# A change to a kernel

A Trainium2 kernel in raw Bass. Each change is traced through the code before it is run; then its result is given, and at the end why.

## The inputs

From the reference program:

~~~python
D_MODEL = 1024
BATCH = 1
SEQ = 256
DEPTH = 2
MIX_WIDTH = D_MODEL
RWKV_WIDTH = MIX_WIDTH // 2
HEAD_SIZE = 64
RWKV_HEADS = RWKV_WIDTH // HEAD_SIZE
DECAY_LORA = 64
AAA_LORA = 64
MV_LORA = 32
GATE_LORA = 128
RWKV_COLS = 3 * RWKV_WIDTH + DECAY_LORA + AAA_LORA + GATE_LORA
POOL_WIDTH = MIX_WIDTH - RWKV_WIDTH
POOL_WINDOWS = (2, 4, 8, 16)
POOL_GROUP = POOL_WIDTH // len(POOL_WINDOWS)
IN_COLS = RWKV_COLS + POOL_WIDTH
GN_EPS = 64e-5
NORM_EPS = 1e-6
N_KEYS = 128
N_EXPERTS = N_KEYS * N_KEYS
PEER_HEADS = 8
PEER_QDIM = 256
PEER_HALF = PEER_QDIM // 2
PEER_TOPK = 16
TOK_BLOCK = 128
N_A_LAYERS = DEPTH // 2
N_B_LAYERS = DEPTH - N_A_LAYERS
D_RNN = D_MODEL
LRU_HEADS = 4
LRU_BLOCK = D_RNN // LRU_HEADS
CONV_WIDTH = 4
LRU_C = 8.0
MLA_HEADS = 16
QK_NOPE = 64
QK_ROPE = 32
V_HEAD = 64
Q_LORA = 384
KV_LORA = 256
ROPE_THETA = 10000.0
Q_BLOCK = 128
ATTN_SCALE = 1.0 / math.sqrt(QK_NOPE + QK_ROPE)
N_EXPERTS_2 = N_KEYS * N_KEYS
PEER_HALF_2 = PEER_QDIM // 2
def setup_inputs(seed=0):
    out = dict(first_inputs(seed))
    for name, value in second_inputs(seed + 1).items():
        if name != "x":
            out[name + "_2"] = value
    return out
def setup_inputs(seed=0):
    import zlib
    import numpy as np
    out = dict(_drawn_inputs(seed))
    spreads = {}
    factors = {'ln1_g': 4.77,
     'w_up': 5.05,
     'a0': 3.014,
     'a_up': 3.254,
     'vres_down': 5.455,
     'vres_mu': 6.845,
     'vres_v0': 5.183,
     'vres_up': 5.301,
     'k_k': 43.416,
     'k_a': 4.692,
     'r_k': 3.383,
     'lnx_g': 23.485,
     'lnx_b': 21.514,
     'pool_scale': 5.471,
     'ln2_g': 3.833,
     'lnf_g': 3.636,
     'norm_mix_g_2': 2.712,
     'norm_ffn_g_2': 3.09,
     'lru_ba_2': 8.0,
     'lru_bx_2': 5.598,
     'kv_ada_b_2': 5.929,
     'kv_norm_g_2': 8.0,
     'mla_kv_latent_g_2': 7.328,
     'mla_q_latent_g_2': 8.0,
     'final_g_2': 7.761}
    for name, (base, spread) in spreads.items():
        noise = np.random.default_rng([zlib.crc32(name.encode()), seed]).standard_normal(out[name].shape)
        drawn = base * np.exp(spread * noise) if base else spread * noise
        out[name] = __import__('jax').numpy.asarray(drawn.astype(out[name].dtype))
    for name, factor in factors.items():
        out[name] = (out[name] * factor).astype(out[name].dtype)
    return out
~~~

## The kernel

This version passes the check below. Parts that the changes do not touch are left out, as marked.

~~~python
from contextlib import ExitStack, contextmanager
import numpy as np
import concourse.bass as bass
from concourse import mybir
F32 = mybir.dt.float32
F32R = mybir.dt.float32r
U32 = mybir.dt.uint32
I32 = mybir.dt.int32
ALU = mybir.AluOpType
ACT = mybir.ActivationFunctionType
AX = mybir.AxisListType
P = 128
T = 256
D = 1024
DC = D // P
# ... lines 16 to 39 left out
for _l in range(4):
    _cols(f"ada_b{_l}", 48)
    _cols(f"mix_g{_l}", 8)
    _cols(f"ffn_g{_l}", 8)
# ... lines 44 to 50 left out
for _n in ("conv_b", "ba", "bx", "lam", "kv_g", "final_g"):
# ... lines 52 to 58 left out
SEGS = {}
FIRST = 16
ADA = {}
def _plan():
    n = w = 0
    for l in range(4):
        mix = [[("in0", 18), ("out0", 8)], [("in1", 19), ("out1", 8)],
               [("lgate", 8), ("lrec", 8), ("lout", 8)],
               [("dkv", 4), ("dq", 3), ("wo", 8)]][l]
# ... lines 68 to 70 left out
        for name, count in mix + [(f"q{l}", 16)]:
            SEGS[name] = (n, count, "w", w)
            n, w = n + count, w + count
        SEGS[f"u{l}"] = (n, KEYS, "u", l)
# ... lines 75 to 78 left out
        SEGS[f"v{l}"] = (n, KEYS, "v", l)
# ... lines 80 to 84 left out
for _name in SEGS:
    TAKEN[_name] = _e
    if _name[0] != "v":
        _e += SEGS[_name][1]
# ... lines 89 to 94 left out
SMALL = {"mix0": 64, "mix1": 128, "mix2": 144, "mix3": 224}
# ... lines 96 to 110 left out
def in_loops(eng, name, a, b, body):
    tiles_in_loops(eng, SEGS[name][0] + a, b - a, lambda n, j, k, i: body(n, j, k + a, i))
def tiles_in_loops(eng, first, count, body):
    k = 0
    while k < count and first + k < RAW:
        body(first + k, first + k, k, None)
        k += 1
    turns = (count - k) // 4
    if turns >= 2:
        with eng.Fori(0, turns) as i:
            for j in range(4):
                body(first + k + j + i * 4, first + k + j, k + j + i * 4, i)
        k += 4 * turns
    while k < count:
        body(first + k, first + k, k, None)
        k += 1
class Seen:
    def __init__(self, eng, chain):
        self.eng, self.chain_sem, self.base, self.here = eng, chain, {}, None
    def __call__(self, sem, k=1):
        if self.here is None:
            self.base[sem.name] = self.base.get(sem.name, 0) + k
            self.eng.wait_ge(sem, self.base[sem.name])
        else:
# ... lines 135 to 137 left out
            self.eng.wait_ge(sem, at if i is None else i * per[sem.name] + at)
    def skip(self, sem, k):
        if self.here is None:
# ... lines 141 to 158 left out
def build(nc, x_in_dram, w_tiles, u_tiles, v_tiles, params, consts, lora, lru_w, mla_w, mla_uv, keys_t, pool_inv,
          positions, out):
    with ExitStack() as ctx:
# ... lines 162 to 174 left out
        mods = sb("mods", [P, 48])
        mod_kv = sb("mod_kv", [P, 16])
# ... lines 177 to 184 left out
        def pcol(name):
            a, n = PCOLS[name]
            return par[:, a:a + n]
# ... lines 188 to 201 left out
        def act_slot(k, i):
            if i is None:
# ... lines 204 to 216 left out
        wide = carve([("w", (DC, T))])["w"]
# ... lines 218 to 360 left out
        def _(sp):
# ... lines 362 to 368 left out
            for name, (first, count, source, s0) in SEGS.items():
                def load(n, j, k, i, name=name, source=source, s0=s0):
                    if i is None and n < RAW:
# ... lines 372 to 382 left out
                if name == "in0":
                    for k in range(count):
# ... lines 385 to 390 left out
                for k in range(min(RAW, count)):
                    load(first + k, first + k, k, None)
                if count > RAW:
                    in_loops(sp, name, RAW, count, load)
            for c in range(DC):
                sp.wait_ge(fin, c + 1)
                sp.dma_start(out[:, c, :], wide[:, c, :]).then_inc(out_done, 16)
            sp.wait_ge(out_done, 16 * DC)
        @block.gpsimd
        def _(pool):
            seen = Seen(pool, chains["pool"])
            def pooling(l):
                pool.wait_ge(small_in, SMALL[f"mix{l}"])
# ... lines 404 to 438 left out
            def fetch_late(l):
                first, count = ADA[l]
                pool.wait_ge(gated, T // 4 * l)
                for t in range(count):
# ... lines 443 to 445 left out
            for l in range(4):
# ... lines 447 to 461 left out
                    a = ml_at("uq")
                    pool.dma_start(arena[:, a:a + 64 * P].rearrange("p (m k) -> p m k", k=P), mla_w).then_inc(small_in, 16)
                    pool.dma_start(ml["uv"], mla_uv).then_inc(small_in, 16)
                    pool.dma_start(ml["posi"].bitcast(I32), positions[0:1, :].broadcast_to([P, T])).then_inc(small_in, 16)
                    for tt in range(TT):
                        pool.dma_start(ml["posqi"][:, tt:tt + 1].bitcast(I32),
                                       positions[0:1, tt * P:(tt + 1) * P].rearrange("a p -> p a")).then_inc(small_in, 16)
                pool.wait_ge(h_split, DC * HSPLIT[f"ffn{l}"])
                pool.dma_start(tk["keys"], keys_t[l]).then_inc(keys_in, 16)
                if l < 3:
                    fetch_late(l + 1)
        @block.scalar
        def _(act):
            seen = Seen(act, chains["act"])
            def upper(n, j, i, name):
                turn = (j // RAW + 1 + FIRST // RAW) if i is None else i + (j // RAW + 1 + FIRST // RAW)
                act.wait_ge(loaded[j % RAW], turn * 16)
# ... lines 479 to 490 stand in the diff
                tiles_in_loops(act, first + 2, count - 2, step)
                for k in (count - 2, count - 1):
                    act.wait_ge(tile_used, first + k + 1)
                    take_out(k, (first + k) % 2).then_inc(taken, 1)
            def at(k):
                return bass.ds(k, 1) if not isinstance(k, int) else slice(k, k + 1)
            def norm():
                seen(ms_ready)
                act.activation(rinv_all, ms_all, ACT.Sqrt).then_inc(root, 1)
            def modulate(shift):
                for c in range(DC):
                    seen(normed)
                    act.activation(h_hi[:, c, :], wide[:, c, :], ACT.Identity, bias=shift[:, c:c + 1]).then_inc(h_up, 1)
            def split_upper(ready):
                for c in range(DC):
                    seen(ready)
                    act.copy(h_hi[:, c, :], wide[:, c, :]).then_inc(h_up, 1)
            def rwkv(l):
                rw = rk["rw"]
                project(f"in{l}", lambda k, b: act.copy(rk["z"][:, at(k), 1:], ps[:, b:b + 1, 0:T]))
                seen(shifted)
                act.activation(rw[0:64, 12, :], rw[0:64, 12, :], ACT.Tanh).then_inc(lora_in, 1)
                act.activation(rw[:, 13, :], rw[:, 13, :], ACT.Sigmoid).then_inc(lora_in, 1)
                seen(lora_mm)
                for g in range(G4):
                    lo, hi = ps[:, 2 + g // 2, (g % 2) * T:(g % 2 + 1) * T], ps[:, 4 + g // 2, (g % 2) * T:(g % 2 + 1) * T]
                    d = act.activation(rk["dec"][:, g, :], lo, ACT.Sigmoid, bias=pcol(f"w0{l}")[:, g:g + 1])
                    act.activation(rk["a"][:, g, :], hi, ACT.Sigmoid, bias=pcol(f"a0{l}")[:, g:g + 1])
                for g in range(G4):
                    ins = act.copy(rk["gate"][:, g, :], ps[:, 6 + g // 2, (g % 2) * T:(g % 2 + 1) * T])
                if l:
                    for g in range(G4):
                        ins = act.activation(rk["tmp"][:, g, :], ps[:, g // 2, (g % 2) * T:(g % 2 + 1) * T], ACT.Sigmoid,
                                             bias=pcol("vres_v0")[:, g:g + 1])
                seen.link(ins)
                act.activation(rk["dec"], rk["dec"], ACT.Exp, scale=-DECAY).then_inc(lora_out, 1)
                seen(hsum)
# ... lines 528 to 533 stand in the diff
                split_upper(mix_ready)
            def chunks(l):
                def out_of(name, k):
                    act.wait_ge(pe_blk, l * PAIR_STEPS + NTH[name, k] + 1)
                    act.copy(pair_at[k][name], pair_bank(NTH[name, k] % 8)).then_inc(blk_copied, 1)
                for name in ("At", "Bt", "Kt", "Vt", "Gm", "XA", "U0"):
                    out_of(name, 0)
# ... lines 541 to 550 stand in the diff
                    act.activation(lr["rg"][:, c, :], ps[:, bank, half], ACT.Sigmoid, bias=pcol("ba")[:, c:c + 1])
                    ins = act.activation(lr["ig"][:, c, :], ps[:, 4 + bank, half], ACT.Sigmoid,
                                         bias=pcol("bx")[:, c:c + 1])
                ins.then_inc(gates_out, 1)
                seen(la_ready)
                act.activation(lr["tau"], lr["la"], ACT.Tanh, scale=-1.0).then_inc(ea_ready, 1)
                act.activation(lr["a"], lr["la"], ACT.Exp).then_inc(ea_ready, 1)
                seen(beta_in)
                act.activation(lr["tau"], lr["tau"], ACT.Sqrt, scale=2.0).then_inc(beta, 1)
                split_upper(mix_ready)
# ... lines 561 to 567 stand in the diff
                act.activation(ml["sin"], ml["sin"], ACT.Sin).then_inc(trig, 1)
# ... lines 569 to 574 stand in the diff
                        seen(pt_mm)
                    s, p, st = (ml[n][:, h % 2] for n in ("s", "p", "st"))
                    for q in range(TT):
                        ins = act.activation(p[:, q, :], s[:, q, :], ACT.Exp, bias=st[:, q:q + 1],
# ... lines 579 to 585 stand in the diff
                    modulate(mod_kv[:, 0:8])
                else:
                    a = 0 if which.startswith("mix") else 24
                    modulate(mods[:, a:a + 8])
            def odd_hots(l):
                away = acc[:, :].rearrange("p (b q k) -> p b q k", b=2, q=4)
                n = T // 8
                def distances(m):
                    if m >= 2:
                        act.wait_ge(weighted, n * l + m - 1)
                    for q in range(4):
                        t = 8 * m + 4 + q
                        ins = act.activation(away[:, m % 2, q, :], iota, ACT.Abs, bias=sel[:, 1, t:t + 1], scale=-1.0)
                    ins.then_inc(away_done, 1)
                def weights(m):
                    act.wait_ge(away_done, n * l + m + 1)
                    if m:
                        act.wait_ge(gates_t, T // 4 * l + 2 * m)
                    for q in range(4):
                        t = 8 * m + 4 + q
                        ins = act.activation(oh2[:, 1, q, :], away[:, m % 2, q, :], ACT.Relu, bias=sel[:, 2, t:t + 1],
                                             scale=minus_w[:, 4 * m + q:4 * m + q + 1])
# ... lines 608 to 613 left out
            def peer(l):
# ... lines 615 to 621 left out
                first = SEGS[name][0]
                def gelu(k, i, b):
                    act.activation(act_slot(k, i), by_quads(ps[:, b, 0:T]), ACT.Gelu).then_inc(taken, 1)
                def step(n, j, k, i):
                    upper(n, j, i, name)
                    gelu(j - first - 2, i, j % 2)
                upper(first, first, None, name)
                upper(first + 1, first + 1, None, name)
# ... lines 630 to 640 left out
                in_loops(act, name, TK_SLOT + 2, KEYS, step)
                for k in (KEYS - 2, KEYS - 1):
                    act.wait_ge(tile_used, first + k + 1)
                    gelu(k, None, (first + k) % 2)
                odd_hots(l)
                name = f"v{l}"
                first = SEGS[name][0]
                act.wait_ge(gated, (T // 4) * (l + 1))
                def upper_gated(k, i, j):
                    act.copy(by_quads(wa_hi[:, j % 4, :]), act_slot(k, i)).then_inc(wah, 1)
                def step(n, j, k, i):
                    upper(n, j, i, name)
                    upper_gated(j - first + 1, i, j + 1)
                upper_gated(0, None, first)
                tiles_in_loops(act, first, KEYS - 1, step)
                upper(first + KEYS - 1, first + KEYS - 1, None, name)
            act.wait_ge(par_in, 32)
            act.activation(c_act[:, 0, :], pcol("c0"), ACT.Silu).then_inc(c_ready, 1)
# ... lines 659 to 674 stand in the diff
        @block.vector
        def _(dve):
            seen = Seen(dve, chains["dve"])
            link = seen.link
            tts, ts, stt, cp = dve.tensor_tensor, dve.tensor_scalar, dve.scalar_tensor_tensor, dve.tensor_copy
            def lower(n, j, name):
# ... lines 681 to 694 stand in the diff
                    lower(first + k, first + k, name)
                    take_out(k - 2, (first + k) % 2).then_inc(taken, 1)
                for k in (count - 2, count - 1):
                    dve.wait_ge(tile_used, first + k + 1)
                    take_out(k, (first + k) % 2).then_inc(taken, 1)
                dve.wait_ge(taken, TAKEN[name] + count)
            def add_bias(l, groups, bank):
                bias = pcol(f"ada_b{l}")
                a, b = 8 * groups[0], 8 * groups[-1] + 8
                if a == 48:
                    return tts(mod_kv[:, :], ps[:, bank, a:b], pcol("kv_ada_b"), ALU.add)
                return tts(mods[:, a:b], ps[:, bank, a:b], bias[:, a:b], ALU.add)
            def first_modulation(l):
                dve.wait_ge(row_turned, TURNED[l - 1] + 2)
                link(add_bias(l, FIRST_GROUPS[l], 5))
            def second_modulation(l):
                dve.wait_ge(row_turned, TURNED[l])
                add_bias(l, SECOND_GROUPS[l], 3).then_inc(mod_ready, 1)
            def fold_first(a, b):
                for k in range(a, b):
                    dve.wait_ge(loaded[k % RAW], 16 * (k // RAW + 1))
                    g, kc = divmod(k, 8)
                    into, c = first_accs[g], c_act[:, 0, kc:kc + 1]
                    if kc == 0:
                        link(ts(into, raw[:, k % RAW, :], c, None, ALU.mult), folded)
                    else:
                        link(stt(into, raw[:, k % RAW, :], c, into, ALU.mult, ALU.add), folded)
            def first_norm():
                dve.wait_ge(x_in, 16)
                square()
                dve.wait_ge(c_ready, 2)
                fold_first(0, 4)
                mean_square()
                fold_first(4, 7)
                inverse_root()
                fold_first(7, FIRST)
# ... lines 731 to 736 stand in the diff
                add_bias(0, SECOND_GROUPS[0], 0)
            def fold_mid(t):
                dve.wait_ge(mid_in[t % 4], 16 * (t // 4 + 1))
                g, kc = divmod(t, 8)
                into, c = first_accs[2 + g], c_act[:, 0, kc:kc + 1]
                if kc == 0:
                    link(ts(into, dve_bufs[t % 4], c, None, ALU.mult), mid_folded)
                else:
                    link(stt(into, dve_bufs[t % 4], c, into, ALU.mult, ALU.add), mid_folded)
            def fold_late(l, g, kc, i):
                at = 64 * (g if i is None else i) + 16 * (kc // 2 + 1) + (0 if i is None else 64 * g)
                dve.wait_ge(ada_in[kc % 2], FOLDS_BEFORE[l] * 8 + at)
                into = late_acc(g if i is None else i + g)
                c, buf = c_act[:, l // 2, kc:kc + 1], fold_bufs[kc % 2]
                if kc == 0:
                    ins = ts(into, buf, c, None, ALU.mult)
                else:
                    ins = stt(into, buf, c, into, ALU.mult, ALU.add)
# ... lines 755 to 762 stand in the diff
                for c in range(0, DC, 2):
                    tts(wide[:, c:c + 2, :], x[:, c:c + 2, :], x[:, c:c + 2, :], ALU.mult).then_inc(squares, 1)
            def mean_square():
                seen(sumsq)
                ts(ms_all, ps[:, 2, 0:T], 1.0 / D, EPS, ALU.mult, ALU.add).then_inc(ms_ready, 1)
            def inverse_root():
                seen(root)
                link(dve.reciprocal(rinv_all, rinv_all))
            def scaled_by(to, g, c, done):
                stt(to[:, c, :], x[:, c, :], g[:, c:c + 1], rinv_all, ALU.mult, ALU.mult).then_inc(done, 1)
            def modulated(shift):
                def lower_of(c):
                    seen(h_up)
                    stt(h_lo[:, c, :], wide[:, c, :], shift[:, c:c + 1], h_hi[:, c, :].bitcast(F32), ALU.add, ALU.subtract)\
                        .then_inc(h_split, 1)
                for c in range(DC):
                    scaled_by(wide, gain, c, normed)
                    if c >= 2:
# ... lines 781 to 789 stand in the diff
                for c in range(DC):
                    seen(h_up)
                    tts(h_lo[:, c, :], wide[:, c, :], h_hi[:, c, :].bitcast(F32), ALU.subtract).then_inc(h_split, 1)
            def rwkv(l):
                z, rw, kk, kp, a, v = rk["z"], rk["rw"], rk["kk"], rk["kp"], rk["a"], rk["rw"][:, 8:12, :]
                r, k, tmp, tmp2 = rw[:, 0:4, :], rw[:, 4:8, :], rk["tmp"], rk["d1"]
                name = f"in{l}"
                first, count = SEGS[name][:2]
# ... lines 798 to 804 stand in the diff
                    lowers(name)
                dve.wait_ge(taken, TAKEN[name] + count)
                link(tts(rw[:, 0:14, :], z[:, 0:14, 0:T], z[:, 0:14, 1:T + 1], ALU.subtract), z_free)
                if l:
                    link(tts(rw[:, 14, :], z[:, 18, 0:T], z[:, 18, 1:T + 1], ALU.subtract))
                for m in range(14 + l):
                    ins = stt(rw[:, m, :], rw[:, m, :], pcol(f"mu{l}")[:, m:m + 1], z[:, m + 4 * (m == 14), 1:],
                              ALU.mult, ALU.add)
                link(ins, shifted)
                if not l:
                    cp(v_first[:, :, :], v)
                for g in range(G4):
                    ins = ts(kk[:, g, :], k[:, g, :], pcol(f"k_k{l}")[:, g:g + 1], None, ALU.mult)
                link(ins)
                seen(lora_out)
                if l:
                    link(tts(v_first[:, :, :], v_first[:, :, :], v, ALU.subtract))
# ... lines 822 to 824 left out
                link(ts(gain[:, 0:4], pcol(f"k_a{l}"), -1.0, 1.0, ALU.mult, ALU.add))
                for g in range(G4):
                    ins = ts(kp[:, g, :], a[:, g, :], pcol(f"k_a{l}")[:, g:g + 1], gain[:, g:g + 1], ALU.mult, ALU.add)
# ... lines 828 to 847 left out
                for g in range(G4):
                    ins = ts(tmp[:, g, :], rk["R"][:, g, :], pcol(f"r_k{l}")[:, g:g + 1], None, ALU.mult)
# ... lines 850 to 903 left out
                for k in both:
                    added("Q", k, "Q", bc(eye))
                def new_state(c):
                    end = rk["Pc"][:, :, c * CH + CH - 1].unsqueeze(2).broadcast_to([P, G4, CH])
                    tts(states[:, c % 2], pair_bank(NTH["W", c // 2] % 8)[:, c % 2], end, ALU.mult)\
                        .then_inc(state_out, 1)
                def read_out(k):
                    cp(chunks_of(rk["y"], k), pair_bank(NTH["Y", k] % 8)).then_inc(state_out, 1)
                sums = l * PAIR_STEPS + NTH["W", 0]
                dve.wait_ge(pe_blk, sums + 1)
                new_state(0)
                dve.wait_ge(pe_blk, sums + 2)
                new_state(1)
                dve.wait_ge(pe_blk, sums + 3)
                read_out(0)
                dve.wait_ge(pe_blk, sums + 4)
                new_state(2)
# ... lines 921 to 926 stand in the diff
                tts(tmp, y, y, ALU.mult).then_inc(hsum_in, 1)
                seen(hsum)
                ts(halves(tmp), ps[:, 4:6, :], 1.0 / 64, GN_EPS, ALU.mult, ALU.add).then_inc(hsum_in, 1)
                seen(hroot)
                link(dve.reciprocal(tmp, tmp))
                link(tts(y, y, tmp, ALU.mult))
                for g in range(G4):
                    ins = ts(y[:, g, :], y[:, g, :], pcol(f"lnx_g{l}")[:, g:g + 1], pcol(f"lnx_b{l}")[:, g:g + 1],
                             ALU.mult, ALU.add)
                link(ins)
                link(tts(y, y, rk["bonus"], ALU.add))
                for g in range(G4):
                    tts(wide[:, g, :], y[:, g, :], rk["gate"][:, g, :], ALU.mult).then_inc(mix_ready, 1)
                seen(pool_mm)
                for g in range(G4):
                    ts(wide[:, 4 + g, :], ps[:, 6 + g // 2, (g % 2) * T:(g % 2 + 1) * T],
                             pcol(f"pool_scale{l}")[:, g:g + 1], None, ALU.mult).then_inc(mix_ready, 1)
                split_lower()
            def lru():
# ... lines 946 to 951 stand in the diff
                dve.wait_ge(taken, TAKEN["lrec"] + 8)
                w = lambda k, c: pcol("conv_w")[:, 8 * k + c:8 * k + c + 1]
                for c in range(DC):
                    ins = ts(xc[:, c, :], rp[:, c, 0:T], w(0, c), pcol("conv_b")[:, c:c + 1], ALU.mult, ALU.add)
                link(ins)
                for k in range(1, 4):
                    for c in range(DC):
                        ins = stt(xc[:, c, :], rp[:, c, k:k + T], w(k, c), xc[:, c, :], ALU.mult, ALU.add)
                    if k < 3:
                        link(ins)
                ins.then_inc(xc_ready, 1)
                link(ts(lr["sp"][:, 2, :], pcol("lam"), -1.0, 0.0, ALU.mult, ALU.max))
# ... lines 964 to 969 stand in the diff
                ins.then_inc(la_ready, 1)
                link(tts(lr["ig"], lr["ig"], xc, ALU.mult))
                seen(ea_ready)
                link(ts(lr["rg"], lr["tau"], 1.0, None, ALU.add))
                link(dve.reciprocal(lr["rg"], lr["rg"]))
                tts(lr["tau"], lr["tau"], lr["rg"], ALU.mult).then_inc(beta_in, 1)
                seen(beta)
                link(tts(lr["ig"], lr["ig"], lr["tau"], ALU.mult))
                seen(ea_ready)
                for c in range(DC):
                    ins = dve.tensor_tensor_scan(lr["hs"][:, c, :], lr["a"][:, c, :], lr["ig"][:, c, :], 0.0,
                                                 ALU.mult, ALU.add)
                    link(ins)
                    tts(wide[:, c, :], lr["gate"][:, c, :], lr["hs"][:, c, :], ALU.mult).then_inc(mix_ready, 1)
# ... lines 984 to 990 stand in the diff
                posf, ang, cos, sin, tmp = ml["posf"], ml["ang"], ml["cos"], ml["sin"], ml["tmp"]
                cp(ml["posq"], ml["posqi"].bitcast(I32))
                link(cp(posf, ml["posi"].bitcast(I32)))
                for tt in range(TT):
                    ins = ts(ml["mask"][:, tt, :], posf, ml["posq"][:, tt:tt + 1], None, ALU.is_le)
                link(ins)
                link(ts(ml["mbias"], ml["mask"], -1.0, -NEG, ALU.add, ALU.mult))
                link(ts(ang, posf, pcol("freq"), None, ALU.mult))
                MAGIC = 12582912.0
                C1, C2 = 6.28125, 0.0019350051879882812
                C3 = 2.0 * np.pi - C1 - C2
                for dst, quarter, add in ((sin, 0.0, 0.0), (cos, 0.25, float(np.pi / 2))):
                    link(ts(tmp[:, 0, :], ang, float(1 / (2 * np.pi)), quarter, ALU.mult, ALU.add))
                    link(ts(tmp[:, 1, :], tmp[:, 0, :], MAGIC, None, ALU.add))
                    link(ts(tmp[:, 1, :], tmp[:, 1, :], MAGIC, None, ALU.subtract))
                    link(stt(dst, tmp[:, 1, :], -C1, ang, ALU.mult, ALU.add))
                    link(stt(dst, tmp[:, 1, :], -C2, dst, ALU.mult, ALU.add))
# ... lines 1008 to 1012 left out
                link(ts(sin, sin, pcol("sign"), None, ALU.mult))
                for lat, n, g in (("ck", 2, "ckv_g"), ("cq", 3, "cq_g")):
# ... lines 1015 to 1019 left out
                    for c in range(n):
                        ins = stt(ml[lat][:, c, :], ml[lat][:, c, :], pcol(g)[:, c:c + 1], ml["rinv"], ALU.mult, ALU.mult)
# ... lines 1022 to 1043 left out
                def scaled(h):
                    s, st = ml["s"][:, h % 2], ml["st"][:, h % 2]
                    seen(sc_mm)
                    link(stt(s, ps[:, 2 + h % 2, :].rearrange("p (q k) -> p q k", q=2), ATT_SCALE, ml["mask"],
                             ALU.mult, ALU.mult))
                    link(tts(s, s, ml["mbias"], ALU.add))
                    link(dve.tensor_reduce(st[:, 4:6], s, AX.X, ALU.max))
                    ts(st[:, 0:2], st[:, 4:6], -1.0, None, ALU.mult).then_inc(sc_ready, 1)
                def weights(h):
                    p, st = ml["p"][:, h % 2], ml["st"][:, h % 2]
                    seen(exp_done)
                    link(dve.reciprocal(st[:, 6:8], st[:, 2:4]))
                    for q in range(TT):
                        ins = ts(p[:, q, :], p[:, q, :], st[:, 6 + q:7 + q], None, ALU.mult)
                    ins.then_inc(p_ready, 1)
                def turned(h):
                    seen(pt_mm)
                    cp(ml["pT"][:, h % 2].rearrange("p a t -> p (a t)"), ps[:, 4 + h % 2, :]).then_inc(pt_out, 1)
# ... lines 1062 to 1067 stand in the diff
                        scaled(h + 1)
                    weights(h)
                    if h >= 1:
                        turned(h - 1)
                    if h >= 3 and h % 2:
                        attended((h - 3) // 2)
                turned(AH - 1)
                attended(AH // 2 - 1)
                split_lower()
            def first8(src, other, val, idx):
                link(dve.max(val[:, 0:8], src))
                dve.max_index(idx[:, 0:8], val[:, 0:8], src)
                return dve.match_replace(other, val[:, 0:8], src, LOWEST)
            def next8(other, val, idx):
                link(dve.max(val[:, 8:16], other))
                return dve.max_index(idx[:, 8:16], val[:, 8:16], other)
            val, idx, idf, cs, ci = tk["val"], tk["idx"].bitcast(U32), tk["idf"], tk["cs"], tk["ci"].bitcast(U32)
            hat, hatu, e, eq = tk["hat"], tk["hatu"].bitcast(U32), tk["e"], tk["eq"]
# ... lines 1086 to 1101 left out
            def choose(l):
                name = f"u{l}"
                first = SEGS[name][0]
# ... lines 1105 to 1110 left out
                for tt in range(TT):
                    for k in range(STEPS):
                        lower(first + STEPS * tt + k, first + STEPS * tt + k, name)
# ... lines 1114 to 1145 left out
                for k in range(a, a + 4):
                    lower(first + k, first + k, name)
                sel_out(1)
                in_loops(dve, name, a + 4, KEYS, lambda n, j, k, i: lower(n, j, name))
# ... lines 1150 to 1180 left out
            def experts_out(l):
                name = f"v{l}"
                first = SEGS[name][0]
                g2 = mods[:, 40:48]
# ... lines 1185 to 1188 left out
                def step(n, j, k, i):
                    lower(n, j, name)
                    lower_gated(k + 1, j - first + 1, i, j + 1)
                lower_gated(0, 0, None, first)
                if l == 3:
                    tiles_in_loops(dve, first, KEYS - 1, step)
                else:
                    groups = ADA[l + 1][1] // 8
                    def steps(a, count, g, i):
                        for k in range(count):
                            s = a + k
                            if i is None:
# ... lines 1201 to 1208 left out
                    if groups == 6:
                        tiles_in_loops(dve, first + 96, KEYS - 1 - 96, lambda n, j, k, i: step(n, j, k + 96, i))
                    else:
                        steps(96, 16, 6, None)
                        steps(112, KEYS - 1 - 112, 7, None)
                lower(first + KEYS - 1, first + KEYS - 1, name)
                dve.wait_ge(tile_used, first + KEYS)
                for tt in range(TT):
                    for half in range(2):
                        ins = cp(sum_sb[:, tt, half * 512:(half + 1) * 512], ps[:, 2 + 2 * tt + half, :])
                ins.then_inc(moe_out, 1)
                for m in range(4):
                    seen(moe_t)
                    for c in range(2):
                        ins = stt(x[:, 2 * m + c, :], ps[:, [6, 7, 0, 1][m], c * T:(c + 1) * T], g2[:, 2 * m + c:2 * m + c + 1],
                                  x[:, 2 * m + c, :], ALU.mult, ALU.add)
                if l in (1, 3):
                    link(ins)
# ... lines 1227 to 1250 stand in the diff
                ins = experts_out(l)
                if l == 1:
                    statistics()
                    for c in range(DC):
                        scaled_by(x, pcol("lnf_g"), c, arena_free)
                    seen(arena_free, DC)
                elif l == 3:
                    statistics()
                    for c in range(DC):
                        scaled_by(wide, pcol("final_g"), c, fin)
                else:
                    link(ins, arena_free)
        @block.tensor
        def _(pe):
            seen = Seen(pe, None)
            mm = pe.matmul
            def products(name, a=0, b=None, fresh=False):
                first, count = SEGS[name][:2]
                def step(n, j, k, i, fresh=False):
                    pe.wait_ge(lo_done, n + 1)
                    if not (TAKEN[name] == 0 and i is None and k < 2):
# ... lines 1272 to 1275 left out
                    for c in range(DC):
                        if fresh:
# ... lines 1278 to 1286 left out
                elif fresh:
                    step(first, first, 0, None, True)
                    a = 1
                in_loops(pe, name, a, b or count, step)
# ... lines 1291 to 1295 left out
            def sum_squares(src, n):
                for c in range(n):
                    if n != DC:
                        if c == 0:
                            seen(squares)
                    elif c % 2 == 0:
                        seen(squares)
                    ins = mm(ps[:, 2, 0:T], ones, src[:, c, :], start=(c == 0), stop=(c == n - 1))
                ins.then_inc(sumsq, 1)
# ... lines 1305 to 1311 left out
            def rwkv(l):
                rw, lw = rk["rw"], rk["lora"]
                products(f"in{l}", fresh=True)
                pe.wait_ge(small_in, SMALL[f"mix{l}"])
# ... lines 1316 to 1437 left out
            def lru():
                products("lgate", fresh=True)
                products("lrec")
                pe.wait_ge(small_in, SMALL["mix2"])
                seen(xc_ready)
                pe.wait_ge(taken, TAKEN["lrec"] + 8)
# ... lines 1444 to 1452 left out
            def attention():
                products("dkv", fresh=True)
                products("dq", fresh=True)
                sum_squares(ml["sq"], 2)
                sum_squares(ml["sq"], 3)
                pe.wait_ge(small_in, SMALL["mix3"])
                seen(lat_in)
                pe.wait_ge(taken, TAKEN["dq"] + 3)
# ... lines 1461 to 1513 left out
            def peer(l):
                products(f"q{l}", fresh=True)
# ... lines 1516 to 1560 left out
                first = SEGS[f"v{l}"][0]
                def step(n, j, k, i):
# ... lines 1563 to 1565 left out
                    one, last = (i is None and k == 0), (i is None and k == KEYS - 1)
                    for tt in range(TT):
                        up = wa_hi[:, b, tt * P:(tt + 1) * P]
                        down = wa_lo[:, b, tt * P:(tt + 1) * P]
                        for half in range(2):
                            cols = slice(half * 512, (half + 1) * 512)
                            o = ps[:, 2 + 2 * tt + half, :]
                            mm(o, up, t_hi[:, j % SPL, cols], start=one, stop=False)
                            mm(o, up, t_lo[:, j % SPL, cols], start=False, stop=False)
                            ins = mm(o, down, t_hi[:, j % SPL, cols], start=False, stop=last)
                    ins.then_inc(tile_used, 1)
                step(first, first, 0, None)
                tiles_in_loops(pe, first + 1, KEYS - 1, lambda n, j, k, i: step(n, j, k + 1, i))
                seen(moe_out)
                for m in range(4):
                    for c in range(2):
                        for tt in range(TT):
                            ins = pe.transpose(ps[:, [6, 7, 0, 1][m], c * T + tt * P:c * T + (tt + 1) * P],
                                               sum_sb[:, tt, (2 * m + c) * P:(2 * m + c + 1) * P], ident)
                    ins.then_inc(moe_t, 1)
# ... lines 1586 to 1596 stand in the diff
                        column_sums(first_accs[g], 5, g)
                else:
                    for g in SECOND_GROUPS[l]:
                        column_sums(late_acc(g), 3, g)
                if l < 2:
                    rwkv(l)
                elif l == 2:
                    lru()
                else:
                    attention()
                products(("out0", "out1", "lout", "wo")[l], fresh=True)
                sum_squares(wide, DC)
                peer(l)
                if l % 2:
                    sum_squares(wide, DC)
def _by_chunk(a, n):
    a = np.asarray(a)
# ... lines 1614 to 1634 left out
def _layout(i):
# ... lines 1636 to 1642 left out
    for l in range(4):
        b = l // 2
        put(f"ada_b{l}", _by_chunk(i["ada_b_2" if b else "ada_b"][l % 2], 48))
        put(f"mix_g{l}", _by_chunk(i["norm_mix_g_2" if b else "ln1_g"][l % 2], 8))
        put(f"ffn_g{l}", _by_chunk(i["norm_ffn_g_2" if b else "ln2_g"][l % 2], 8))
# ... lines 1648 to 1661 left out
    put("kv_g", _by_chunk(i["kv_norm_g_2"], 8))
# ... lines 1663 to 1730 left out
~~~

## The check

Each version is built for the chip and then run in the instruction-level simulator with its race detector on. The run must end, and the outputs must be finite and agree with the reference within bounds. A version can fail by a data race, a semaphore race, a deadlock, NaN or inf, wrong values, a read of memory that it has not written, or a refusal by the build. The simulator fills memory that was never written with NaN and refuses most reads of bytes that still belong to an earlier tile.

## Change 1, to the kernel above

~~~diff
--- before.py
+++ after.py
@@ -479,12 +479,15 @@
                 if j >= SPL:
                     act.wait_ge(tile_used, n - SPL + 1)
                 act.copy(t_hi[:, j % SPL, :], raw[:, j % RAW, :]).then_inc(hi_done, 1)
+            def ahead(name):
+                first = SEGS[name][0]
+                upper(first, first, None, name)
+                upper(first + 1, first + 1, None, name)
             def uppers(name):
-                tiles_in_loops(act, *SEGS[name][:2], lambda n, j, k, i: upper(n, j, i, name))
+                first, count = SEGS[name][:2]
+                tiles_in_loops(act, first + 2, count - 2, lambda n, j, k, i: upper(n, j, i, name))
             def project(name, take_out):
                 first, count = SEGS[name][:2]
-                upper(first, first, None, name)
-                upper(first + 1, first + 1, None, name)
                 def step(n, j, k, i):
                     upper(n, j, i, name)
                     take_out(k, j % 2).then_inc(taken, 1)
@@ -528,6 +531,7 @@
                 act.activation(rk["tmp"].rearrange("p (b g) t -> p b (g t)", b=2), ps[:, 2:4, :], ACT.Sqrt)\
                     .then_inc(hroot, 1)
                 chunks(l)
+                ahead(f"out{l}")
                 seen(hsum_in, 4)
                 act.activation(rk["tmp"], rk["tmp"], ACT.Sqrt).then_inc(hroot, 1)
                 seen(hsum, 3)
@@ -541,10 +545,12 @@
                     out_of(name, 1)
             def lru():
                 project("lgate", lambda k, b: act.activation(lr["gate"][:, at(k), :], ps[:, b:b + 1, 0:T], ACT.Gelu))
+                ahead("lrec")
                 project("lrec", lambda k, b: act.copy(lr["rp"][:, at(k), 3:], ps[:, b:b + 1, 0:T]))
                 seen(sp_a)
                 seen.link(act.activation(lr["sp"][:, 1, :], lr["sp"][:, 0, :], ACT.Exp, scale=-1.0))
                 act.activation(lr["sp"][:, 1, :], lr["sp"][:, 1, :], ACT.Ln, bias=ones[:, 0:1]).then_inc(sp_b, 1)
+                ahead("lout")
                 seen(gates_mm)
                 for c in range(DC):
                     bank, half = c // 2, slice((c % 2) * T, (c % 2 + 1) * T)
@@ -561,7 +567,7 @@
             def attention():
                 project("dkv", lambda k, b: act.copy(
                     ml["ck"][:, k, :] if k < 2 else ml["krz"][:, k - 2, :], ps[:, b, 0:T]))
-                modulate_for("mix3")
+                modulate_for("mix3", "dq")
                 project("dq", lambda k, b: act.copy(ml["cq"][:, k, :], ps[:, b, 0:T]))
                 seen(ang_ready, 2)
                 act.activation(ml["cos"], ml["cos"], ACT.Sin)
@@ -569,6 +575,7 @@
                 for _ in range(2):
                     seen(ms_ready)
                     act.activation(ml["rinv"], ml["rinv"], ACT.Sqrt).then_inc(root, 1)
+                ahead("wo")
                 for h in range(AH):
                     seen(sc_ready)
                     if h >= 2:
@@ -579,7 +586,8 @@
                                              accum_out=st[:, 2 + q:3 + q])
                     ins.then_inc(exp_done, 1)
                 split_upper(av_out)
-            def modulate_for(which):
+            def modulate_for(which, then):
+                ahead(then)
                 if which != "mix3":
                     norm()
                 if which == "kv":
@@ -659,16 +667,16 @@
             act.activation(c_act[:, 1, :], pcol("c1"), ACT.Silu).then_inc(c_ready, 1)
             for l in range(4):
                 if l == 3:
-                    modulate_for("kv")
+                    modulate_for("kv", "dkv")
                     attention()
                 else:
-                    modulate_for(f"mix{l}")
+                    modulate_for(f"mix{l}", ("in0", "in1", "lgate")[l])
                     if l < 2:
                         rwkv(l)
                     else:
                         lru()
                 uppers(("out0", "out1", "lout", "wo")[l])
-                modulate_for(f"ffn{l}")
+                modulate_for(f"ffn{l}", f"q{l}")
                 peer(l)
                 if l % 2:
                     norm()
@@ -681,14 +689,17 @@
                 dve.wait_ge(hi_done, n + 1)
                 tts(t_lo[:, j % SPL, :], raw[:, j % RAW, :], t_hi[:, j % SPL, :].bitcast(F32),
                     ALU.subtract).then_inc(lo_done, 1)
+            def ahead(name):
+                first = SEGS[name][0]
+                lower(first, first, name)
+                lower(first + 1, first + 1, name)
             def lowers(name):
-                tiles_in_loops(dve, *SEGS[name][:2], lambda n, j, k, i: lower(n, j, name))
+                first, count = SEGS[name][:2]
+                tiles_in_loops(dve, first + 2, count - 2, lambda n, j, k, i: lower(n, j, name))
             def at(k):
                 return bass.ds(k, 1) if not isinstance(k, int) else slice(k, k + 1)
             def add_products(name, gate):
                 first, count = SEGS[name][:2]
-                lower(first, first, name)
-                lower(first + 1, first + 1, name)
                 def take_out(k, b):
                     return stt(x[:, k, :], ps[:, b, 0:T], gate[:, k:k + 1], x[:, k, :], ALU.mult, ALU.add)
                 for k in range(2, count):
@@ -731,6 +742,7 @@
                 dve.wait_ge(row_turned, 2)
                 link(tts(mods[:, 0:16], ps[:, 5, 0:16], pcol("ada_b0")[:, 0:16], ALU.add))
                 link(stt(gain[:, :], mods[:, 8:16], 1.0, pcol("mix_g0"), ALU.add, ALU.mult))
+                ahead("in0")
                 modulated(mods[:, 0:8])
             def late_modulation():
                 dve.wait_ge(row_turned, 6)
@@ -755,8 +767,10 @@
                 ins.then_inc(late_folded, 1)
                 done = g * 8 + kc + 1 if i is None else i * 8 + (g * 8 + kc + 1)
                 dve.wait_ge(late_folded, done + FOLDS_BEFORE[l])
-            def statistics():
+            def statistics(then=None):
                 square()
+                if then:
+                    ahead(then)
                 mean_square()
                 inverse_root()
             def square():
@@ -781,9 +795,13 @@
                         lower_of(c - 2)
                 lower_of(DC - 2)
                 lower_of(DC - 1)
-            def norm(g, scale, shift, fresh=True):
-                if fresh:
-                    statistics()
+            def norm(g, scale, shift, then, modulation=None):
+                if then == "dq":
+                    ahead(then)
+                else:
+                    statistics(then)
+                if modulation is not None:
+                    first_modulation(modulation)
                 link(stt(gain[:, :], scale, 1.0, g, ALU.add, ALU.mult))
                 modulated(shift)
             def split_lower():
@@ -798,7 +816,8 @@
                 link(dve.memset(z[:, :, 0:1], 0.0))
                 if l == 0:
                     for m in range(count):
-                        lower(first + m, first + m, name)
+                        if m >= 2:
+                            lower(first + m, first + m, name)
                         if m < 16:
                             fold_mid(m)
                 else:
@@ -921,6 +940,7 @@
                 dve.wait_ge(pe_blk, sums + 5)
                 read_out(1)
                 y = rk["y"]
+                ahead(f"out{l}")
                 seen(hsum)
                 halves = lambda b: b.rearrange("p (b g) t -> p b (g t)", b=2)
                 link(stt(halves(y), ps[:, 2:4, :], -1.0 / 64, halves(y), ALU.mult, ALU.add))
@@ -946,6 +966,7 @@
                 rp, xc = lr["rp"], lr["xc"]
                 lowers("lgate")
                 link(dve.memset(rp[:, :, 0:3], 0.0))
+                ahead("lrec")
                 lowers("lrec")
                 link(ts(lr["sp"][:, 0, :], pcol("lam"), -1.0, None, ALU.mult))
                 tts(lr["sp"][:, 0, :], lr["sp"][:, 0, :], pcol("lam"), ALU.max).then_inc(sp_a, 1)
@@ -964,6 +985,7 @@
                 seen(sp_b)
                 link(tts(lr["sp"][:, 2, :], lr["sp"][:, 2, :], lr["sp"][:, 1, :], ALU.add))
                 link(ts(lr["sp"][:, 3, :], lr["sp"][:, 2, :], -8.0, None, ALU.mult))
+                ahead("lout")
                 seen(gates_out)
                 for c in range(DC):
                     ins = ts(lr["la"][:, c, :], lr["rg"][:, c, :], lr["sp"][:, 3, c:c + 1], None, ALU.mult)
@@ -984,7 +1006,7 @@
                 split_lower()
             def attention():
                 lowers("dkv")
-                norm(pcol("mix_g3"), mods[:, 8:16], mods[:, 0:8], fresh=False)
+                norm(pcol("mix_g3"), mods[:, 8:16], mods[:, 0:8], "dq")
                 lowers("dq")
                 dve.wait_ge(taken, TAKEN["dq"] + 3)
                 dve.wait_ge(small_in, SMALL["mix3"])
@@ -1062,6 +1084,7 @@
                 def attended(pair):
                     seen(av_mm)
                     cp(wide[:, pair, :], ps[:, 6 + pair % 2, 0:T]).then_inc(av_out, 1)
+                ahead("wo")
                 scaled(0)
                 for h in range(AH):
                     if h + 1 < AH:
@@ -1227,24 +1250,22 @@
                 return ins
             dve.wait_ge(par_in, 32)
             for l in range(4):
-                if l:
-                    first_modulation(l)
                 if l == 3:
-                    norm(pcol("kv_g"), mod_kv[:, 8:16], mod_kv[:, 0:8])
+                    norm(pcol("kv_g"), mod_kv[:, 8:16], mod_kv[:, 0:8], "dkv", 3)
                     second_modulation(l)
                     attention()
                 else:
                     if l == 0:
                         first_norm()
                     else:
-                        norm(pcol(f"mix_g{l}"), mods[:, 8:16], mods[:, 0:8])
+                        norm(pcol(f"mix_g{l}"), mods[:, 8:16], mods[:, 0:8], ("in0", "in1", "lgate")[l], l)
                         second_modulation(l)
                     if l < 2:
                         rwkv(l)
                     else:
                         lru()
                 add_products(("out0", "out1", "lout", "wo")[l], mods[:, 16:24])
-                norm(pcol(f"ffn_g{l}"), mods[:, 32:40], mods[:, 24:32])
+                norm(pcol(f"ffn_g{l}"), mods[:, 32:40], mods[:, 24:32], f"q{l}")
                 lowers(f"q{l}")
                 choose(l)
                 gates(l)
@@ -1586,11 +1607,11 @@
             pe.wait_ge(par_in, 32)
             seen(c_ready, 2)
             for l in range(4):
+                sum_squares(wide, DC)
                 if l:
                     pe.wait_ge(late_folded, FOLDS_BEFORE[l + 1])
                     for g in FIRST_GROUPS[l]:
                         column_sums(late_acc(g), 5, g)
-                sum_squares(wide, DC)
                 if l == 0:
                     for g in range(2):
                         pe.wait_ge(folded, 8 * g + 8)
~~~

### Trace

1. Hunks, in the diff's order.
- ACT 479: new `ahead(name)` issues `upper` for a segment's first two tiles. `uppers` starts at tile 2 and `project` drops its own two. Touches `loaded`, `tile_used`, `hi_done`, `t_hi`.
- ACT `rwkv`: `ahead(out{l})` after `chunks`.
- ACT `lru`: `ahead("lrec")`, `ahead("lout")`.
- ACT `attention`: `modulate_for("mix3", "dq")`, `ahead("wo")`.
- ACT `modulate_for(which, then)`: `ahead(then)` now comes before `norm()`.
- ACT main loop: names passed (`in0` for l=0, `q{l}` for ffn, and so on).
- DVE: `ahead` is the mirror with `lower`. `lowers` starts at 2 and `add_products` loses its two.
- DVE `first_norm`: `ahead("in0")` before `modulated`.
- DVE `statistics(then)`: `ahead` between squares and mean square.
- DVE `norm`: new arguments, with `first_modulation` after the statistics.
- DVE `rwkv`: l=0 skips m<2, and `ahead(out{l})` precedes `seen(hsum)`.
- DVE `lru` and `attention`: `ahead` for lrec, lout, dq, wo.
- DVE main loop: `first_modulation` moved inside `norm`.
- PE: `sum_squares` (bank 2) before the wait on `late_folded` and `column_sums` (bank 5).

2. Value of RAW, whose definition is left out. `tiles_in_loops` runs four static bodies per turn, with `first + k + j + i * 4` as n and `first + k + j` as j. `upper` picks `raw[:, j % RAW, :]` and `loaded[j % RAW]` from the static j, so adding 4 must keep the slot: RAW divides 4. Its wait value is `i + (j // RAW + 1 + FIRST // RAW)`, which rises by one load per turn of four tiles. One load per slot per four tiles means RAW = 4, so `FIRST // RAW` is 4.

3. ACT start, l=0. After the two Silu activations comes `modulate_for("mix0", "in0")`. Its first act is now `ahead("in0")`, with `SEGS["in0"]` at first = 0 (`n = w = 0`). `upper(0, 0, None, "in0")` computes turn = 0 + 1 + 4 = 5 and waits for `loaded[0]` ≥ 80. Only afterwards does `norm()` run `seen(ms_ready)` and the Sqrt with `.then_inc(root, 1)`. Question: can `loaded[0]` reach 80 before ACT has raised `root`?

4. DVE start, l=0. `first_norm` runs `square()`, `dve.wait_ge(c_ready, 2)`, `fold_first(0, 4)`, `mean_square()`, `fold_first(4, 7)`, `inverse_root()`, `fold_first(7, FIRST)`. In `fold_first`, tile k waits for `loaded[k % RAW]` ≥ `16 * (k // RAW + 1)` and reads `raw[:, k % RAW, :]`. Slot 0 therefore holds modulation tiles 0, 4, 8, 12 at counts 16, 32, 48, 64. Tile 0 of `in0` is its fifth load, at 80.

5. Progress of DVE. `c_ready` reaches 2 from the Silus, which precede ACT's new wait. Tiles 0 to 3 fold. `mean_square` gets `sumsq` from PE: its `sum_squares(wide, DC)` for l=0 follows `seen(c_ready, 2)` and needs only `squares`. DVE raises `ms_ready` and folds tiles 4, 5 and 6. Then `inverse_root` does `seen(root)`, the first use of that semaphore, so it needs 1. No `root` increment precedes `norm()` on ACT in this layer; the other printed ones are in attention at l=3. DVE stops with tiles 0 to 6 folded.

6. Loads available then. Tile 8 may overwrite tile 4 in slot 0, giving `loaded[0]` = 48. Tile 12 must not overwrite tile 8 until DVE has folded tile 8, which belongs to `fold_first(7, FIRST)`, after the stopped instruction. The SP lines that gate these loads are left out. However, `fold_first` must find tile 8 in slot 0 in program order after `inverse_root`, and `folded` is incremented per tile for such a gate. A load not gated on it would race with the read at `raw[:, k % RAW, :]` in the passing kernel too. So `loaded[0]` stays at 48 at most, below 80.

7. The loop closes: ACT waits for `loaded[0]` ≥ 80, SP needs folds 8 and 12, DVE waits for `root` ≥ 1, and ACT raises `root` only after its wait. Before the change, ACT issued Sqrt first and reached `upper(0, ...)` inside `project` after `modulate`, when all 16 tiles had been folded. DVE's own `ahead("in0")` sits after the folds and is harmless, but it is not reached.

8. Other `modulate_for` places. For `q{l}`, ACT `ahead` needs `tile_used` of the preceding out tiles. PE raises it in `products(out)`, before the `sum_squares` that DVE awaits. DVE issues `square()` and then its two `lower`s, needing `hi_done` only. No cycle shows there.

9. `ahead("dq")`: ACT has taken out all `dkv` tiles and DVE has finished `lowers("dkv")`. Both run it before modulation and meet at `hi_done`. PE is past its `dkv` products. `ahead("lrec")` is similar: `project("lgate")` ends with waits for the last two `tile_used` values.

10. `ahead("out{l}")`: ACT runs it after `chunks` and before `seen(hsum_in, 4)`. DVE runs it after `read_out(1)` and before `seen(hsum)`. All in-tiles are consumed by then, so neither waits on the other's later work. `lout` comes after `sp_b` on both engines, and `wo` before the head loop on both. `add_products` starts at k=2, so tile counts on `lo_done` and `hi_done` keep their order: each segment gets its first two once.

11. PE hunk. `sum_squares` writes bank 2 and depends on `squares`. DVE now squares before `first_modulation`, which waits for `row_turned`, fed by `column_sums` into bank 5. PE's order of sums first and columns second matches the DVE order. No cycle is visible, and `late_folded` was raised in the preceding layer's `experts_out`.

12. Weighing: the finding of step 7 is at the start of the kernel and holds on any schedule, since each wait is in an in-order stream. Nothing later can be reached. The hidden SP lines could only free it by overwriting unfolded modulation tiles. The forecast is a deadlock among ACT, DVE and the loading queue at l=0.

Verdict before the run: it deadlocks (chance of passing: 4 in 100).

### Result

The version deadlocked.

~~~text
DeadlockException: Deadlock detected!
simulate(): machine quiescent with 53 timeline(s) still parked — deadlock:
  core 0 I-1053: parked on SemWait { wait: SyncWait { sync_type: semaphore, id: 112, ant_name: Some("folded"), wait_mode: sem_ge_imm, wait_value: Some(12), wait_reg: None }, receive_overhead_ns: 8 }
  core 0 I-12834: parked on SemWait { wait: SyncWait { sync_type: semaphore, id: 112, ant_name: Some("folded"), wait_mode: sem_ge_imm, wait_value: Some(8), wait_reg: None }, receive_overhead_ns: 29 }
  core 0 I-1554: parked on SemWait { wait: SyncWait { sync_type: semaphore, id: 100, ant_name: Some("loaded0"), wait_mode: sem_ge_imm, wait_value: Some(80), wait_reg: None }, receive_overhead_ns: 8 }
[cut]
~~~

## Trying a fix

Step 7 found it: `loaded0` at 80 is ACT's `ahead("in0")`; `folded` at 8 matches PE's `8 * g + 8`, while DVE stops at 7. For `mix0` alone, ACT must raise `root` before `ahead`, matching DVE's order.

~~~diff
--- before.py
+++ after.py
@@ -588,6 +588,8 @@
                 split_upper(av_out)
             def modulate_for(which, then):
+                if which == "mix0":
+                    norm()
                 ahead(then)
-                if which != "mix3":
+                if which not in ("mix0", "mix3"):
                     norm()
                 if which == "kv":
~~~

At `mix0` the Sqrt now frees `inverse_root`, the remaining folds free the loads, and `ahead("in0")` meets DVE's lowers before `modulated`. Other layers keep `ahead` before `norm`, as `statistics(then)` lowers before `mean_square`; moving those as well would deadlock. No count changes. The risk is a second fault in the other early tiles or in the moved bank 2 sums, which the first run never reached; steps 8 to 11 argue against one. Chance of passing: 80 in 100.

The patched version passed the check.

The run confirms that issuing `ahead("in0")` after `norm()` ends the deadlock, and the outputs agree with the reference; the patched version was not run on a chip. It cures the fault; ACT still splits the first two `in0` tiles before its modulation, but only after the Sqrt. No hunk was tested alone. By the printed lines the cycle could also be broken on DVE, by folding tiles 7 to 15 before `inverse_root()` in `first_norm`; that was not run.

## Why change 1 failed

The Trainium skill ("PSUM — Partial Sum Buffer") gives the deciding rule: the queues of ACT and DVE are strict FIFO, so neither stream passes an unmet wait. Before the change, program order protected these lines: ACT issued the Sqrt in `norm()` first and reached the `in0` tiles inside `project`.

A chip would hang as well: these are real semaphore waits, and the Trainium skill ("Debugging Trainium Hangs") lists unsatisfiable waits as a cause of hangs. Not run on a chip.

The trace in hindsight. The forecast before the change's run was right. Step 7 decided it, with the wait from step 3 and the stop from step 5; all three hold. Step 2 inferred RAW = 4 from the loop, and the printed wait on `loaded0` supports it. Step 6 rested on left-out SP lines; it argued the gate from the reads of `raw`, and the message shows waits on `folded` without naming their queue. The patched version settles the doubts of steps 8 to 11 for the simulator: it keeps every other early call and ends.

To carry over. When a wait for a reused buffer is hoisted above an increment on the same engine, count which earlier loads fill that slot and check that their consumer does not need that increment first, especially in the first layer, where the slots serve another purpose.
